# A change to a kernel

A Trainium2 kernel in raw Bass. Each change is traced through the code before it is run; then its result is given, and at the end why.

## The inputs

From the reference program:

~~~python
D_MODEL = 2048
BATCH = 1
SEQ = 256
DEPTH = 1
D_RNN = 2048
N_RNN_BLOCKS = 8
RNN_BLOCK = D_RNN // N_RNN_BLOCKS
CONV_WIDTH = 4
LRU_C = 8.0
N_Q_HEADS = 32
N_KV_HEADS = 4
HEAD_DIM = 64
Q_GROUP = N_Q_HEADS // N_KV_HEADS
WINDOW = 128
ATTN_BLOCK = 128
ROPE_THETA = 10000.0
D_FF = 4 * D_MODEL
RMS_EPS = 1e-6
NEG_INF = -1e30
IN_SPLITS = (D_RNN, D_RNN, N_Q_HEADS * HEAD_DIM, N_KV_HEADS * HEAD_DIM, N_KV_HEADS * HEAD_DIM, D_MODEL, D_MODEL)
IN_OFFSETS = tuple(int(o) for o in np.cumsum(IN_SPLITS)[:-1])
D_IN = int(sum(IN_SPLITS))
Q_CHUNK = 128
A_CONFIGS = ((128, 1), (512, 4), (2048, 16))
N_A_GROUPS = len(A_CONFIGS)
A_HEADS_PER_GROUP = 4
A_HEADS = N_A_GROUPS * A_HEADS_PER_GROUP
A_BLOCK = 128
B_HEADS = 8
MOBA_BLOCK = 256
MOBA_TOPK = 3
C_KV_HEADS = 3
C_GROUP = 4
C_HEADS = C_KV_HEADS * C_GROUP
CMP_STRIDE = 16
CMP_LEN = 2 * CMP_STRIDE
CMP_HIDDEN = 128
SLC_BLOCK = 64
SLC_TOPN = 16
WIN = 512
FORCE_SCORE = 1e9
N_HEADS = A_HEADS + B_HEADS + C_HEADS
def setup_inputs(seed=0):
    out = dict(first_inputs(seed))
    for name, value in second_inputs(seed + 1).items():
        if name != "x":
            out[name + "_2"] = value
    return out
def setup_inputs(seed=0):
    import zlib
    import numpy as np
    out = dict(_drawn_inputs(seed))
    spreads = {}
    factors = {'b_rg_a': 8.0,
     'b_rg_x': 8.0,
     'attn_sinks': 3.353,
     'norm_attn_2': 4.933,
     'conv_b_2': 6.184,
     'norm_mlp_2': 5.65}
    for name, (base, spread) in spreads.items():
        noise = np.random.default_rng([zlib.crc32(name.encode()), seed]).standard_normal(out[name].shape)
        drawn = base * np.exp(spread * noise) if base else spread * noise
        out[name] = __import__('jax').numpy.asarray(drawn.astype(out[name].dtype))
    for name, factor in factors.items():
        out[name] = (out[name] * factor).astype(out[name].dtype)
    return out
~~~

## The kernel

This version passes the check below. Parts that the changes do not touch are left out, as marked.

~~~python
from contextlib import ExitStack
import concourse.bass as bass
import numpy as np
from concourse import mybir
F32 = mybir.dt.float32
F32R = mybir.dt.float32r
I32 = mybir.dt.int32
ALU = mybir.AluOpType
ACT = mybir.ActivationFunctionType
AX = mybir.AxisListType
P = 128
S = 256
D = 2048
NC_D = D // P
EPS = 1e-6
HD = 64
# ... lines 17 to 19 left out
HALF = SUB // 2
# ... lines 21 to 40 left out
for _name, _n, _ in STREAM:
# ... lines 42 to 45 left out
N_PARAM = 0
# ... lines 47 to 57 left out
        self.eng, self.sem, self.base, self.i, self.per, self.k = eng, sem, 0, 0, 0, 0
# ... lines 59 to 85 left out
def program(nc, dram):
    with ExitStack() as ctx:
# ... lines 88 to 100 left out
        w_raw = place("w_raw", [P, 2, SUB * P])
# ... lines 102 to 104 left out
        h2 = place("h2", [P, NC_D, 2, S], F32R)
        h_hi, h_lo = h2[:, :, 0, :], h2[:, :, 1, :]
# ... lines 107 to 170 left out
        par = place("par", [P, N_PARAM])
        const = place("const", [P, N_CONST])
        ones = place("ones", [P, P])
# ... lines 174 to 197 left out
        bias_line = nc.dram_tensor("bias_line", (32, 512), F32, kind="Internal").ap()
        PS = ctx.enter_context(nc.psum_tensor("PS", [P, 8, 512], F32))
        def sem(name):
            return ctx.enter_context(nc.semaphore(name))
# ... lines 202 to 207 stand in the diff
        w_landed = [sem(f"w_landed{s}") for s in range(2)]
        hi_ready = sem("hi_ready")
        lo_ready = sem("lo_ready")
        half_done = sem("half_done")
# ... lines 212 to 222 left out
        raw_hi = sem("raw_hi")
        raw_lo = sem("raw_lo")
# ... lines 225 to 316 left out
        def units_done(u):
            return 4 + 2 * u + 2
        block = ctx.enter_context(nc.Block())
        @block.sync
# ... lines 321 to 328 stand in the diff
            def load(name, lo, hi, subs):
                with sp.Fori(lo, hi) as i:
                    for s in range(2):
                        load_unit(name, i, s, subs)
            def load_bias(buf, e, slot, head):
                base = bias_rows[head]
                for blk, (c0, n) in enumerate([(0, P), (P, S)]):
                    src = bass.AP(base.tensor, base.offset + (S - 1 - P * blk), [[511, P], [1, n]])
                    sp.dma_start(buf[:, slot, c0:c0 + n], src).then_inc(bias_landed[e], 16)
            bias_buf = [bias_a, bias_b]
            def load_biases(job0, head0, slots, t, e):
                sp.wait_ge(s2_read, job0 + 2 * t + e + 1)
                for g in range(slots):
# ... lines 342 to 351 stand in the diff
                if name == "MA":
                    sp.wait_ge(o1_free, 1 + NC_D)
                    sp.dma_start(table[:], dram["table"]).then_inc(late_landed, 16)
                if name == "A2":
                    sp.wait_ge(bias_stored, 512)
                    sp.wait_ge(std_ready, 5)
                    with sp.Fori(0, n // 2) as i:
# ... lines 359 to 377 left out
                elif name == "OA":
                    load_unit(name, 0, 0, subs)
                    with sp.Fori(0, 3) as t:
# ... lines 381 to 386 left out
            for g in range(4):
                own = slice(4 * g, 4 * g + 4)
                sp.wait_ge(x_new, 32 + 4 * g + 4)
                sp.dma_start(dram["out"][:, own, :], qy[:, own, :]).then_inc(out_stored, 16)
            sp.wait_ge(out_stored, 64)
        @block.gpsimd
        def _(pool):
            pool.sem_inc(ss_step, 2)
            pool.wait_ge(x_landed[3], 16)
            pool.dma_start(const[:], dram["const"]).then_inc(small_landed, 16)
            pool.dma_start(pos_i[:], dram["pos"].partition_broadcast(P)).then_inc(small_landed, 16)
            pool.dma_start(sinks[:], dram["sinks"].partition_broadcast(P)).then_inc(small_landed, 16)
# ... lines 399 to 417 left out
            pool.dma_start(mask1[:], dram["mask1"]).then_inc(mask1_landed, 16)
# ... lines 419 to 438 left out
            for norm in range(1, 4):
                if norm % 2:
                    add_squares(norm)
                elif norm == 2:
                    pool.wait_ge(line_stored, 64)
                    for hd in range(32):
                        pool.wait_ge(half_done, units_done(U0["DN0"] + 2 * hd))
# ... lines 446 to 450 left out
            pool.dma_start(cw1[:], dram["cw1"]).then_inc(consts2_landed, 16)
            pool.wait_ge(half_done, units_done(U0["C2"]))
            pool.dma_start(cw2[:], dram["cw2"]).then_inc(consts2_landed, 16)
            pool.dma_start(cpe[:], dram["cpe"]).then_inc(consts2_landed, 16)
            pool.wait_ge(bias_stored, 512)
            pool.dma_start(cmask[:], dram["cmask"]).then_inc(consts2_landed, 16)
# ... lines 457 to 467 left out
            for kv in range(KV_C):
                for uu in range(2):
# ... lines 470 to 475 left out
                    for half in range(2):
                        own, other = slice(HD * half, HD * half + HD), slice(HD - HD * half, P - HD * half)
                        pool.tensor_copy(q2s[own, 1, :], qk2[other, 20 + 2 * kv + uu, :]).then_inc(q2_swapped, 1)
# ... lines 479 to 520 left out
        def _(pe):
            pe.sem_inc(half_done, 4)
# ... lines 523 to 527 left out
            def half_unit(u, s, hf, n, bank, rhs, k0, start, stop, ready=None, wide=True, slot=None, order=None):
                if wide:
                    w0, w1 = ((slot if slot is not None else w2[:, 2 * s + hf])[:, part, :] for part in range(2))
                    pe.wait_ge(hi_ready, 2 * u + hf + 1)
                    for k in range(n):
                        if ready:
                            pe.wait_ge(ready[0], ready[1] + k0 + k + 1)
                        pe.matmul(PS[:, bank, :], w0[:, k * P:(k + 1) * P],
                                  rhs[:, k0 + k].rearrange("p a b -> p (a b)"), start=start and k == 0, stop=False)
                    pe.wait_ge(lo_ready, 4 + 2 * u + hf + 1)
                    for k in range(n):
                        mm = pe.matmul(PS[:, bank, S:2 * S], w1[:, k * P:(k + 1) * P],
                                       rhs[:, k0 + k, 0, :], start=False, stop=stop and k == n - 1)
                    mm.then_inc(half_done, 1)
                else:
                    pe.wait_ge(lo_ready, 4 + 2 * u + hf + 1)
                    order = list(order or range(n))
                    for k in order:
                        if ready:
                            pe.wait_ge(ready[0], ready[1] + k0 + k + 1)
                        w0, w1 = (w[:, 2 * s + hf, k * P:(k + 1) * P] for w in (w_hi, w_lo))
                        r = rhs[:, k0 + k]
                        last = stop and k == order[-1]
                        acc = PS[:, bank, 0:S]
                        pe.matmul(acc, w0, r[:, 0, :], start=start and k == order[0], stop=False)
                        pe.matmul(acc, w0, r[:, 1, :], start=False, stop=False)
# ... lines 554 to 566 stand in the diff
                        mm = pe.matmul(PS[:, bank, S:2 * S], w_lo[:, 2 * s + hf, k * P:(k + 1) * P],
                                       rhs[:, k0 + offs[hf] + k, 0, :], start=False, stop=stop and hf == 1 and k == n1 - 1)
                    mm.then_inc(half_done, 1)
            def first_pair(name, rhs, ready, norm, n_hi, bank):
                u, pair = U0[name], [(0, 0), (1, 1)]
                pe.wait_ge(acc_free, T0[name] + 2)
                def follow(k):
                    if norm is not None:
                        add_square(norm, k)
                    pe.wait_ge(ready[0], ready[1] + k + 1)
                def high(s, hf, k):
                    c = HALF * hf + k
                    pe.matmul(PS[:, bank + s, :], w_hi[:, 2 * s + hf, k * P:(k + 1) * P], rhs[:, c].rearrange("p a b -> p (a b)"),
                              start=c == 0, stop=False)
                def low_part(s, hf, k):
# ... lines 582 to 597 stand in the diff
                    follow(HALF + k)
                    for s in range(2):
                        high(s, 1, k)
                        mm = low_part(s, 1, k)
                mm.then_inc(half_done, 3)
            def first_three(name, rhs, ready, extra, banks):
                u = U0[name]
                pe.wait_ge(acc_free, T0[name] + 2)
                pe.wait_ge(hi_ready, 2 * u + 5)
                pe.wait_ge(lo_ready, 4 + 2 * u + 5)
                for hf in range(2):
                    if hf:
                        pe.wait_ge(hi_ready, 2 * u + 6)
                        pe.wait_ge(lo_ready, 4 + 2 * u + 6)
                    slots = [joint_place(extra, n, hf) for n in range(3)]
                    for k in range(HALF):
                        c = HALF * hf + k
                        pe.wait_ge(ready[0], ready[1] + c + 1)
# ... lines 616 to 620 left out
                    mm.then_inc(half_done, 5 if hf else 1)
            def product_three(name, n, rhs, ready, extra, banks, behind):
                u = U0[name]
                def unit(c, bank, evicted):
                    pe.wait_ge(acc_free, 2 + T0[name] + evicted)
                    half_unit(u + c, c % 2, 0, HALF, bank, rhs, 0, True, False)
                    half_unit(u + c, c % 2, 1, HALF, bank, rhs, HALF, False, True)
                first_three(name, rhs, ready, extra, banks)
# ... lines 629 to 632 left out
                for upto, then in behind:
# ... lines 634 to 638 left out
                    return
                with pe.Fori(done // 2, n // 2) as i:
                    for s in range(2):
                        pe.wait_ge(acc_free, T0[name] + 2 * i + s + 1)
# ... lines 643 to 655 stand in the diff
                            mid(i, s)
                        half_unit(u, s, 1, n1, s, rhs, n0, False, True, follow, wide)
                        if norm == 5 and follow:
# ... lines 659 to 668 stand in the diff
                    pair(i)
            def product2(name, n, rhs, ready, subs=SUB):
                n0, n1 = split_sizes(subs)
                def pair(i):
                    for s in range(2):
                        pe.wait_ge(acc_free, T0[name] + 2 * i + s + 1)
                        for part in range(2):
                            u = U0[name] + 4 * i + 2 * s + part
                            follow = ready if isinstance(i, int) and s == 0 else None
                            if follow:
                                half_unit(u, part, 0, n0, s, rhs, part * subs, part == 0, False, follow)
                                half_unit(u, part, 1, n1, s, rhs, part * subs + n0, False, part == 1, follow)
                            else:
                                whole_unit(u, part, n0, n1, s, rhs, part * subs, part == 0, part == 1)
# ... lines 683 to 685 left out
                if name == "DN1":
                    for k in range(2 * n - 8, 2 * n):
                        s, part = k // 2 % 2, k % 2
                        pe.wait_ge(acc_free, T0[name] + k // 2 + 1)
                        for hf in range(2):
                            half_unit(U0[name] + k, part, hf, HALF, s, rhs, HALF * (2 * part + hf), part + hf == 0, part + hf == 2,
                                      slot=turned(w3c, (k - 26) % 3, hf) if k > 24 else None)
            def pair_v(name, i, first, odd, mid=None):
# ... lines 694 to 699 left out
                for s in range(2):
                    if s and mid:
                        mid()
                    for hf in range(2):
                        pe.wait_ge(lo_ready, 4 + 2 * (U0[name] + 2 * i + s) + hf + 1)
                        for k in range(HALF // 2):
                            w0, w1 = (w[:, 2 * s + hf, k * S:(k + 1) * S] for w in (w_hi, w_lo))
                            c = HALF * s + HALF // 2 * hf + k
                            for th in range(2):
                                acc = PS[:, 5 * odd + th, 0:S]
                                a0, a1 = (a[:, c, th * P:(th + 1) * P] for a in (h_hi, h_lo))
# ... lines 711 to 713 left out
                        mm.then_inc(half_done, 1)
            def sum_features(norm):
                if norm in (0, 2, 4, 5):
# ... lines 717 to 719 left out
                    pe.matmul(PS[:, 7, 0:S], ones[:], sq_sum[:], start=True, stop=True).then_inc(sums_ready, 1)
                    if norm in (2, 5):
                        return
                    for th in range(2):
                        mm = pe.matmul(PS[:, 6, th:th + 1], sq_sum[:, th * P:(th + 1) * P], ones[:, 0:1], start=True, stop=True)
# ... lines 725 to 728 left out
                pe.matmul(PS[:, 7, 0:S], ones[:], sq_sum[:], start=True, stop=False)
                if norm == 1:
                    keep_busy(4, d_hi[:, 0, 0:P], d2[:, 0].rearrange("p a b -> p (a b)"))
                elif norm == 3:
                    keep_busy(4, u_hi[:, 0, 0:P], u2[:, 0].rearrange("p a b -> p (a b)"))
                pe.wait_ge(sq_ready, NC_D * (norm + 1))
                pe.matmul(PS[:, 7, 0:S], ones[:], tmp[1][:, 0:S], start=False, stop=True).then_inc(sums_ready, 1)
            def add_square(norm, c):
                if c == 0:
                    pe.wait_ge(std_ready, norm)
                    pe.wait_ge(ss_step, 2 + NC_D * norm)
                pe.wait_ge(sq_ready, NC_D * norm + c + 1)
                mm = pe.matmul(PS[:, 7, 0:S], ones[:], tmp[c % 2][:, 0:S], start=c == 0, stop=c == NC_D - 1)
                mm.then_inc(ss_step if c < NC_D - 1 else sums_ready, 1)
# ... lines 743 to 750 stand in the diff
                for hx in range(4):
                    s, hf = hx // 2, hx % 2
                    u = U0["RG"] + 2 * bh + s
                    pe.wait_ge(lo_ready, 4 + 2 * u + hf + 1)
# ... lines 755 to 765 left out
                    mm.then_inc(half_done, 1)
# ... lines 767 to 771 left out
            def rotate_mid(i, s):
                if not (isinstance(i, int) and s == 0):
                    rotate(2 * i + s - 1, 1 - s)
            product("Q", 18, h2, mid=rotate_mid, peel=True)
            rotate(17, 1)
            product("Y", 16, h2)
# ... lines 778 to 907 left out
            def scores_c(e):
                own, other = slice(HD * e, HD * e + HD), slice(HD - HD * e, P - HD * e)
# ... lines 910 to 1045 left out
            for h in range(NC_D // 2):
                pe.wait_ge(acc_free, T0["OB"] + max(1, 2 * h))
                pe.wait_ge(lo_ready, 4 + 2 * U0["OB"] + h + 1)
# ... lines 1049 to 1051 left out
                for n, (j, k) in enumerate(steps):
# ... lines 1053 to 1059 left out
                    mm = pe.matmul(acc, w1, h_hi[:, 6 + k, :], start=False, stop=k == SUB_B - 1)
                mm.then_inc(half_done, 1)
            for hx in range(2):
                product(f"FU{hx}", 44, f2, ready=None if hx else (h_ready, 4 + 2 * NC_D),
# ... lines 1064 to 1066 left out
        names = [n for n, _, _ in STREAM]
        subs_of = {n: k for n, _, k in STREAM}
        pairs_of = {n: k // 2 for n, k, _ in STREAM}
# ... lines 1070 to 1087 left out
                link.end(trips)
        @block.scalar
        def _(act):
            link = Link(act, act_link)
# ... lines 1092 to 1098 stand in the diff
                n, off = (n0, 0) if hf == 0 else (n1, n0)
                if hf == 0:
                    act.wait_ge(w_landed[s], 16 * pair + 16)
                act.wait_ge(half_done, 4 * pair + 2 * s + hf + 1)
                act.activation(w_hi[:, 2 * s + hf, 0:n * P], w_raw[:, s, off * P:(off + n) * P], ACT.Copy)\
                    .then_inc(hi_ready, 1)
# ... lines 1105 to 1113 left out
            def unit_part_hi(pair, s, hf, dst, done):
                act.wait_ge(w_landed[s], 16 * pair + 16)
                act.wait_ge(half_done, done)
                act.activation(dst, w_raw[:, s, hf * HALF * P:(hf + 1) * HALF * P], ACT.Copy).then_inc(hi_ready, 1)
# ... lines 1118 to 1132 left out
            def gain_hi(gain, behind):
                for i in range(NC_D // 2):
                    for c in (2 * i, 2 * i + 1):
                        act.wait_ge(x_new, n_x[0] + (2 * i + 2 if i else c + 1))
                        act.activation(h_hi[:, c, :], x[:, c, :], ACT.Identity, scale=pcol(gain, c)).then_inc(h_hi_ready, 1)
                    behind(i)
                n_x[0] += NC_D
            def wide_square(out, k):
                own = slice(4 * k, 4 * k + 4)
                act.activation(out[:, own, :], x[:, own, :], ACT.Square).then_inc(sq_ready, 4)
# ... lines 1143 to 1145 left out
            def branch_gain(gain, c):
                act.activation(qy[:, c, :], qy[:, c, :], ACT.Identity, scale=pcol(gain, c)).then_inc(gain_scaled, 1)
# ... lines 1148 to 1152 left out
            def round_h(gain):
                with act.Fori(0, NC_D // 4) as i:
                    for s in range(4):
                        c = 4 * i + s
                        act.wait_ge(hv_ready, n_hv[0] + c + 1)
                        act.activation(h_hi[:, c, :], tmp[(4, 5, 0, 1)[s]][:, 0:S], ACT.Identity, scale=pcol(gain, c))\
                            .then_inc(h_hi_ready, 1)
                n_hv[0] += NC_D
            def raw_high(k):
                act.wait_ge(x_landed[k], 16)
# ... lines 1163 to 1185 stand in the diff
                act.wait_ge(xr_ready, 2 + c + 1)
                act.activation(d_hi[:, c, :], xr[:, c, :], ACT.Copy).then_inc(xr_hi, 1)
            def x_lower(c, s):
                act.wait_ge(half_done, units_done(U0["X"] + c))
# ... lines 1190 to 1192 left out
            def tap(c, s):
                act.wait_ge(x_scaled, c + 1)
                act.activation(tmp[2 + s][:, 0:S], tmp[s][:, 3:3 + S], ACT.Identity, scale=pcol("conv_w", 4 * c + 3),
                               bias=pcol("conv_b", c)).then_inc(tap_ready, 1)
            def body(i):
                for s in range(2):
                    c, pair = 2 * i + s, U0["X"] // 2 + i
                    x_lower(c, s)
                    half_hi(pair + 1, s, 0, SUB)
                    conv_hi(c - 2)
# ... lines 1203 to 1208 stand in the diff
            act.activation(rstd_tok[:, 0:2], PS[:, 6, 0:2], ACT.Sqrt, bias=eps[:, 0:1], scale=1.0 / D).then_inc(tok_std, 1)
            x_lower(0, 0)
            x_lower(1, 1)
            half_hi(1, 1, 0, SUB)
# ... lines 1213 to 1223 left out
            for bh in range(2):
                for mat in range(2):
                    u, pair = U0["RG"] + 2 * bh + mat, U0["RG"] // 2 + bh
                    for hf in range(2):
                        act.wait_ge(half_done, 4 + 2 * u + hf + 1)
                        for t in range(4):
                            c = 8 * bh + 4 * hf + t
                            bank = 2 + 2 * hf + t // 2
                            ins = act.activation(gates[:, 16 * mat + c, :], PS[:, bank, t % 2 * S:(t % 2 + 1) * S],
                                                 ACT.Sigmoid, bias=pcol("b_rg_x" if mat else "b_rg_a", c))
# ... lines 1234 to 1241 left out
            def rope_in(c, s):
                act.wait_ge(half_done, units_done(U0["Q"] + c))
# ... lines 1244 to 1264 left out
            def y_lower(c, s):
                act.wait_ge(half_done, units_done(U0["Y"] + c))
# ... lines 1267 to 1296 left out
            act.wait_ge(half_done, units_done(U0["V"] + 1))
# ... lines 1298 to 1330 left out
            def body(i, n):
                for s in range(2):
# ... lines 1333 to 1337 left out
                    act.activation(h_hi[:, c, :], qy[:, c, :], ACT.Copy).then_inc(ya_hi, 1)
# ... lines 1339 to 1473 left out
            def values(name, i, odd, col, n=SUB, mid=None):
# ... lines 1475 to 1478 left out
                act.wait_ge(half_done, units_done(U0[name] + 2 * i + 1))
# ... lines 1480 to 1603 left out
            for h in range(NC_D // 2 + 1):
                if h < NC_D // 2:
                    next_hi(U0["OB"] // 2 + h // 4, h // 2 % 2, SUB, h % 2)
                if h:
                    act.wait_ge(acc_free, 2 + T0["OB"] + 2 * h)
                    for c in (2 * h - 2, 2 * h - 1):
                        act.activation(f_hi[:, c, :], x[:, c, :], ACT.Identity, scale=pcol("norm_mlp_2", c)).then_inc(h_hi_ready, 1)
                    if h % 2 == 0:
                        own = slice(2 * h - 4, 2 * h)
                        act.activation(x_sq[:, own, :], x[:, own, :], ACT.Square).then_inc(sq_ready, 4)
            n_sq[0] += NC_D
            n_v = 0
            for hx in range(2):
                name = f"FU{hx}"
                def low_copy(i, s):
                    act.wait_ge(half_done, units_done(U0[name] + 2 * i + s))
# ... lines 1620 to 1645 left out
                if hx == 0:
                    def body(i, n):
                        for s in range(2):
                            pair = U0["FD0"] // 2 + 2 * i + s
                            if not isinstance(i, int) or i + s:
# ... lines 1651 to 1653 left out
                else:
                    act.preload_act_table(ACT.Sqrt)
                    def body(i, n):
                        for s in range(2):
                            pair = U0["FD1"] // 2 + 2 * i + s
                            if not isinstance(i, int) or i + s:
# ... lines 1660 to 1662 left out
                            act.activation(qy[:, 2 * i + s, :], x[:, 2 * i + s, :], ACT.Identity,
                                           scale=pcol("norm_final_2", 2 * i + s)).then_inc(out_scaled, 1)
# ... lines 1665 to 1668 left out
        def _(dve):
            link = Link(dve, dve_link)
            tt, ts, stt = dve.tensor_tensor, dve.tensor_scalar, dve.scalar_tensor_tensor
            dve.memset(ones[:], 1.0)
            dve.memset(eps[:], EPS)
            for credit, n in [(lo_ready, 4), (xr_ready, 2), (lru_pre, 2), (rope_done, 2), (yr_ready, 2), (s1_read, 2),
                              (o1_free, 1), (s2_read, 2), (o2_free, 1), (u_ready, 2), (h_ready, 4)]:
                dve.sem_inc(credit, n)
# ... lines 1677 to 1682 stand in the diff
            tt(lam[:, 1, :], lam[:, 0, :], lm, ALU.min).then_inc(lam_exp_in, 1)
            def half_lo(pair, s, hf, subs):
                n0, n1 = split_sizes(subs)
                n, off = (n0, 0) if hf == 0 else (n1, n0)
                slot = 2 * s + hf
                dve.wait_ge(hi_ready, 4 * pair + 2 * s + hf + 1)
                tt(w_lo[:, slot, 0:n * P], w_raw[:, s, off * P:(off + n) * P],
                   w_hi[:, slot, 0:n * P].bitcast(F32), ALU.subtract).then_inc(lo_ready, 1)
# ... lines 1691 to 1705 left out
            def normalise(gain, mid=None):
# ... lines 1707 to 1712 left out
                def lo(p, b):
                    for s in range(2):
                        c = 2 * p + s
                        dve.wait_ge(h_hi_ready, n_h[0] + c + 1)
                        stt(h_lo[:, c, :], tmp[bufs[b] + s][:, 0:S], pcol(gain, c), h_hi[:, c, :].bitcast(F32),
                            ALU.mult, ALU.subtract).then_inc(h_ready, 1)
# ... lines 1719 to 1738 left out
            def add_branch(next_gain=None):
                inverse_deviation()
                def scaled(p):
                    dve.wait_ge(gain_scaled, n_b[0] + 2 * p + 2)
                    own = bass.ds(2 * p, 2)
                    tt(qy[:, own, :], qy[:, own, :], rstd_twice, ALU.mult).then_inc(branch_scaled, 2)
                def add(p):
                    dve.wait_ge(branch_scaled, n_b[0] + 2 * p + 2)
                    own = bass.ds(2 * p, 2)
                    tt(x[:, own, :], x[:, own, :], qy[:, own, :], ALU.add).then_inc(x_new, 2)
# ... lines 1749 to 1760 left out
                else:
# ... lines 1762 to 1767 left out
                    gain_lo(0, h_lo, h_hi, next_gain)
                    add(1)
                    gain_lo(1, h_lo, h_hi, next_gain)
# ... lines 1771 to 1780 left out
                    n_h[0] += NC_D
                if not next_gain:
                    with dve.Fori(0, NC_D // 2 - 1) as p:
                        scaled(p + 1)
# ... lines 1785 to 1803 stand in the diff
            link(tt(x_sq[:, 0:4, :], x_sq[:, 0:4, :], x_sq[:, 4:8, :], ALU.add))
            dve.wait_ge(sq_ready, 12)
            link(tt(x_sq[:, 0:4, :], x_sq[:, 0:4, :], x_sq[:, 8:12, :], ALU.add))
            dve.wait_ge(sq_ready, 16)
# ... lines 1808 to 1810 left out
            def conv_lo(c):
                dve.wait_ge(xr_hi, c + 1)
                tt(d_lo[:, c, :], xr[:, c, :], d_hi[:, c, :].bitcast(F32), ALU.subtract).then_inc(xr_lo, 1)
            def join_halves(c, s):
                dve.wait_ge(x_low, c + 1)
                pad = tmp[s][:, 3:3 + S]
                bank = s if not isinstance(c, int) or c > 1 else 2 + s
# ... lines 1818 to 1822 left out
            def conv_w(c, k):
                return pcol("conv_w", 4 * c + k)
            def body(i):
                for s in range(2):
# ... lines 1827 to 1830 left out
                    tap2 = link.mark(stt(t2, pad[:, 2:2 + S], conv_w(c - 1, 2), t2, ALU.mult, ALU.add))
# ... lines 1832 to 1834 left out
                    tap1 = link.mark(stt(t2, pad[:, 1:1 + S], conv_w(c - 1, 1), t2, ALU.mult, ALU.add))
# ... lines 1836 to 1838 left out
                    stt(xr[:, c - 1, :], pad[:, 0:S], conv_w(c - 1, 0), t2, ALU.mult, ALU.add).then_inc(xr_ready, 1)
# ... lines 1840 to 1854 left out
            stt(xr[:, 0, :], tmp[0][:, 0:S], conv_w(0, 0), tmp[2][:, 0:S], ALU.mult, ALU.add).then_inc(xr_ready, 1)
# ... lines 1856 to 1866 left out
            stt(xr[:, 15, :], tmp[1][:, 0:S], conv_w(15, 0), last_t, ALU.mult, ALU.add).then_inc(xr_ready, 1)
# ... lines 1868 to 1912 left out
            def log_decay(c):
                r = gates[:, c, :]
                stt(r, r, sp8[:, bass.ds(c, 1)], is_reset[:], ALU.mult, ALU.add).then_inc(lru_log, 1)
            def gated_x(c):
                tt(gates[:, NC_D + c, :], gates[:, NC_D + c, :], xr[:, c, :], ALU.mult)
            def decay(c, s):
                dve.wait_ge(lru_act, c + 1)
                stt(gates[:, c, :], a_sq[:, c, :], 1.0, tmp[4 + s][:, 0:S], ALU.add, ALU.mult).then_inc(lru_pre, 1)
# ... lines 1921 to 1968 left out
            def y_part(c, s):
                dve.wait_ge(y_hi, c + 1)
                tt(d_lo[:, c, :], tmp[4 + s][:, 0:S], d_hi[:, c, :].bitcast(F32), ALU.subtract).then_inc(y_lo, 1)
# ... lines 1972 to 2044 left out
            for gp in range(2):
                def body(i):
                    tile = 8 * gp + i
                    pair = U0["G"] // 2 + tile
                    def gate(e):
                        dve.wait_ge(half_done, units_done(U0["G"] + 2 * tile + e))
# ... lines 2051 to 2070 left out
            def scale_gates(p):
                dve.wait_ge(acc_free, 2 + T0["MR"])
                own = bass.ds(2 * p, 2)
                tt(gates[:, own, :], gates[:, own, :], windows(rstd_g, 0, P, 0, [[0, 2], [1, S]]), ALU.mult)                    .then_inc(gate_scaled, 2)
            scale_gates(0)
            def body(i, n):
                for s in range(2):
# ... lines 2078 to 2082 left out
                    tt(h_lo[:, c, :], qy[:, c, :], h_hi[:, c, :].bitcast(F32), ALU.subtract).then_inc(ya_lo, 1)
                    dve.wait_ge(sg_ready, c + 1)
                    dve.wait_ge(half_done, units_done(U0["MR"] + c))
# ... lines 2086 to 2089 left out
            def mix_part(c, s):
                dve.wait_ge(mix_hi, c + 1)
                tt(d_lo[:, c, :], tmp[4 + s][:, 0:S], d_hi[:, c, :].bitcast(F32), ALU.subtract).then_inc(mix_lo, 1)
            def body(i, n):
                for s in range(2):
# ... lines 2095 to 2099 left out
                    dve.wait_ge(half_done, units_done(U0["MA"] + c))
# ... lines 2101 to 2110 left out
            def body(i, n):
                for s in range(2):
                    c = 2 * i + s
                    next_lo(U0["O"] // 2 + i, s, n)
                    dve.wait_ge(half_done, units_done(U0["O"] + c))
# ... lines 2116 to 2118 left out
            def joint_lo(name, c, hf, extra):
                pair, s = U0[name] // 2 + c // 2, c % 2
                hi, lo = (joint_place(extra, c, hf)[:, part, :] for part in range(2))
                dve.wait_ge(hi_ready, 4 * pair + 2 * s + hf + 1)
                tt(lo, w_raw[:, s, hf * HALF * P:(hf + 1) * HALF * P], hi.bitcast(F32), ALU.subtract).then_inc(lo_ready, 1)
            def last_of_o(c):
                dve.wait_ge(half_done, units_done(U0["O"] + c))
# ... lines 2126 to 2140 left out
            for hx in range(2):
                def up_part(c, s):
                    dve.wait_ge(u_hi_ready, n_u + c + 1)
                    tt(u_lo[:, c, :], tmp[4 + s][:, 0:S], u_hi[:, c, :].bitcast(F32), ALU.subtract).then_inc(u_ready, 1)
                def merge_up(c, s, bank):
                    dve.wait_ge(half_done, units_done(U0[f"UP{hx}"] + c))
                    merge(tmp[s][:, 0:S], bank).then_inc(acc_free, 1)
                def relu_square(c, s):
                    dve.wait_ge(acc_free, 2 + T0[f"UP{hx}"] + c + 1)
                    stt(tmp[4 + s][:, 0:S], tmp[s][:, 0:S], 0.0, tmp[s][:, 0:S], ALU.max, ALU.mult).then_inc(relu_ready, 1)
# ... lines 2151 to 2162 left out
                if hx == 0:
                    pair = U0["UP0"] // 2
                    joint_lo("UP0", 3, 0, (w3u, w4u))
                    dve.wait_ge(half_done, units_done(U0["UP0"] + 2))
# ... lines 2167 to 2199 left out
                def body(i, n):
                    for s in range(2):
# ... lines 2202 to 2205 left out
                        dve.wait_ge(half_done, units_done(2 * pair + 1))
# ... lines 2207 to 2219 left out
                for c in range(12, NC_D):
# ... lines 2221 to 2224 left out
                    dve.wait_ge(half_done, units_done(2 * pair + 1))
# ... lines 2226 to 2236 left out
            def project(name, i, s, n, out):
                next_lo(U0[name] // 2 + i, s, n)
                dve.wait_ge(half_done, units_done(U0[name] + 2 * i + s))
                merge(out, s).then_inc(acc_free, 1)
            def merge_c2(c, bank):
                dve.wait_ge(half_done, units_done(U0["C2"] + c))
# ... lines 2243 to 2250 left out
            dve.wait_ge(half_done, units_done(U0["C2"] + 2))
# ... lines 2252 to 2337 left out
            def tile_c(t, more):
                for e in range(2):
# ... lines 2340 to 2346 left out
                    dve.wait_ge(half_done, units_done(U0["A2"] + k))
# ... lines 2348 to 2354 left out
            dve.wait_ge(half_done, units_done(U0["B2"] + 6))
# ... lines 2356 to 2396 left out
            def join(name, c, bank):
                dve.wait_ge(half_done, 4 + 2 * U0[name] + c + 1)
# ... lines 2399 to 2414 left out
            def out_b(t):
                dve.wait_ge(o2_hi, 12 + t + 1)
                out_lo(h_lo[:, 6 + t, :], h_hi[:, 6 + t, :], 7, 0).then_inc(o2_free, 1)
# ... lines 2418 to 2443 left out
            for h in range(NC_D // 2):
                next_lo(U0["OB"] // 2 + h // 4, h // 2 % 2, SUB, h % 2)
                dve.wait_ge(half_done, 4 + 2 * U0["OB"] + h + 1)
                own = slice(2 * h, 2 * h + 2)
                tt(x[:, own, :], PS[:, 2 * (h % 2):2 * (h % 2) + 2, 0:S], x[:, own, :], ALU.add).then_inc(acc_free, 2)
# ... lines 2449 to 2461 left out
            def join_x(name):
                def body(i, n):
                    for s in range(2):
# ... lines 2465 to 2469 left out
                        dve.wait_ge(half_done, units_done(2 * pair + 1))
# ... lines 2471 to 2474 left out
            for hx in range(2):
# ... lines 2476 to 2479 left out
                def hidden_lo(i):
                    dve.wait_ge(u_hi_ready, 2 * FF1_H + n_v + i + 1)
                    tt(u_lo[:, i, :], tmp[2][:, 0:S], u_hi[:, i, :].bitcast(F32), ALU.subtract).then_inc(u_ready, 1)
# ... lines 2483 to 2518 left out
            for g in range(4):
                own = slice(4 * g, 4 * g + 4)
                tt(qy[:, own, :], qy[:, own, :], windows(tmp[3], 0, P, 0, [[0, 4], [1, S]]), ALU.mult).then_inc(x_new, 4)
# ... lines 2522 to 2534 left out
def kernel(**inputs):
# ... lines 2536 to 2611 left out
    dram = {k: nc.dram_tensor(f"in_{k}", v.shape, mybir.dt.from_np(v.dtype), kind="ExternalInput").ap()
            for k, v in arrays.items()}
    dram["out"] = nc.dram_tensor("out", (P, NC_D, S), F32, kind="ExternalOutput").ap()
# ... lines 2615 to 2618 left out
~~~

## The check

Each version is built for the chip and then run in the instruction-level simulator with its race detector on. The run must end, and the outputs must be finite and agree with the reference within bounds. A version can fail by a data race, a semaphore race, a deadlock, NaN or inf, wrong values, a read of memory that it has not written, or a refusal by the build. The simulator fills memory that was never written with NaN and refuses most reads of bytes that still belong to an earlier tile. The race detector takes semaphore waits and drains, with what follows from them, as order. Queue order serves between TensorE's matmuls and transposes, except in the row-tile case below; on another engine it does not order a compute instruction's write after an earlier compute instruction's read, whatever the distance. It also counts as data races, when nothing orders them, two engines on one PSUM bank and 32-partition quadrant, reads included; two matmuls from different row tiles of one tiling mode into one bank and quadrant; and two Pool instructions in which different Q7 cores both read or both write the same 16 partitions, the cores being counted from each operand's start partition. A wait on an engine's compute instruction covers its earlier compute instructions. Most reads of SBUF or PSUM bytes last written under another tensor's name are refused, padding included.

## Change 1, to the kernel above

~~~diff
--- before.py
+++ after.py
@@ -202,6 +202,8 @@
         def pcol(name, c, width=1):
             return par[:, bass.ds(PARAM_COLS[name] + c, width)]
         par_landed = sem("par_landed")
+        gain_landed = sem("gain_landed")
+        w_first = [sem(f"w_first{s}") for s in range(2)]
         small_landed = sem("small_landed")
         x_landed = [sem(f"x_landed{k}") for k in range(4)]
         late_landed = sem("late_landed")
@@ -321,8 +323,17 @@
         def _(sp):
             def load_x(k):
                 sp.dma_start(x[:, 4 * k:4 * k + 4, :], dram["xt"][:, 4 * k:4 * k + 4, :]).then_inc(x_landed[k], 16)
+            def load_first(s, hf):
+                own = slice(hf * HALF * P, (hf + 1) * HALF * P)
+                sp.dma_start(w_raw[:, s, own], dram["w_X"][s][:, own]).then_inc((w_landed if hf else w_first)[s], 16)
             load_x(0)
+            load_first(0, 0)
             load_x(1)
+            load_first(1, 0)
+            load_first(0, 1)
+            load_first(1, 1)
+            load_x(2)
+            load_x(3)
             def load_unit(name, i, s, subs):
                 sp.wait_ge(lo_ready, 2 * U0[name] + 2 + 4 * i + 2 * s)
                 sp.dma_start(w_raw[:, s, 0:subs * P], dram["w_" + name][2 * i + s]).then_inc(w_landed[s], 16)
@@ -342,10 +353,6 @@
                     load_bias(bias_buf[e], e, g, head0 + 4 * g + 2 * t + e)
             for name, n, subs in STREAM:
                 if name == "X":
-                    for s in range(2):
-                        sp.dma_start(w_raw[:, s, :], dram["w_X"][s]).then_inc(w_landed[s], 16)
-                    load_x(2)
-                    load_x(3)
                     sp.wait_ge(lo_ready, 4 + 3)
                     load(name, 1, n // 2, subs)
                     continue
@@ -554,13 +561,15 @@
                         mm = pe.matmul(acc, w1, r[:, 0, :], start=False, stop=last)
                     if stop or len(order) == n:
                         mm.then_inc(half_done, 1)
-            def whole_unit(u, s, n0, n1, bank, rhs, k0, start, stop):
+            def whole_unit(u, s, n0, n1, bank, rhs, k0, start, stop, between=None):
                 sizes, offs = (n0, n1), (0, n0)
                 for hf in range(2):
                     pe.wait_ge(hi_ready, 2 * u + hf + 1)
                     for k in range(sizes[hf]):
                         pe.matmul(PS[:, bank, :], w_hi[:, 2 * s + hf, k * P:(k + 1) * P],
                                   rhs[:, k0 + offs[hf] + k].rearrange("p a b -> p (a b)"), start=start and hf + k == 0, stop=False)
+                if between:
+                    between()
                 for hf in range(2):
                     pe.wait_ge(lo_ready, 4 + 2 * u + hf + 1)
                     for k in range(sizes[hf]):
@@ -582,16 +591,17 @@
                     c = HALF * hf + k
                     return pe.matmul(PS[:, bank + s, S:2 * S], w_lo[:, 2 * s + hf, k * P:(k + 1) * P], rhs[:, c, 0, :],
                                      start=False, stop=c == NC_D - 1)
-                pe.wait_ge(hi_ready, 2 * u + n_hi)
-                for k in range(HALF):
-                    follow(k)
-                    for s in range(2):
+                for s in range(2):
+                    pe.wait_ge(hi_ready, 2 * u + s + 1)
+                    for k in range(HALF):
+                        if s == 0:
+                            follow(k)
                         high(s, 0, k)
-                pe.wait_ge(lo_ready, 4 + 2 * u + n_hi)
-                for s in range(2):
+                    pe.wait_ge(lo_ready, 4 + 2 * u + s + 1)
                     for k in range(HALF):
                         mm = low_part(s, 0, k)
-                mm.then_inc(half_done, 1)
+                    if s == 0:
+                        mm.then_inc(half_done, 1)
                 pe.wait_ge(hi_ready, 2 * u + 4)
                 pe.wait_ge(lo_ready, 4 + 2 * u + 4)
                 for k in range(HALF):
@@ -643,13 +653,13 @@
                         whole_unit(u + 2 * i + s, s, HALF, HALF, s, rhs, 0, True, True)
             def product(name, n, rhs, mid=None, peel=False, subs=SUB, ready=None, norm=None, first=0, wide=True, joint=0, behind=None, bank=0):
                 n0, n1 = split_sizes(subs)
-                def pair(i, fresh=False):
+                def pair(i, fresh=False, between=None):
                     for s in range(2):
                         u = U0[name] + 2 * i + s
                         follow = ready if isinstance(i, int) and s == 0 else None
                         pe.wait_ge(acc_free, T0[name] + 2 * i + s + (0 if norm == 5 and follow else 1) - 2 * fresh)
                         if mid is None and not follow:
-                            whole_unit(u, s, n0, n1, s, rhs, 0, True, True)
+                            whole_unit(u, s, n0, n1, s, rhs, 0, True, True, between if s == 0 else None)
                             continue
                         half_unit(u, s, 0, n0, s, rhs, 0, True, False, follow, wide)
                         if mid is not None:
@@ -659,10 +669,8 @@
                             sum_features(norm)
                 if joint:
                     first_pair(name, rhs, ready, norm, n_hi=joint, bank=bank)
-                    if behind:
-                        behind()
                     if bank:
-                        pair(1, fresh=True)
+                        pair(1, fresh=True, between=behind)
                 elif peel or ready:
                     pair(0)
                 with pe.Fori(2 if bank else 1 if peel or ready else first, n // 2) as i:
@@ -743,8 +751,8 @@
             def keep_busy(n, a, b):
                 for _ in range(n):
                     pe.matmul(PS[:, 6, :], a, b, start=True, stop=True)
-            pe.wait_ge(raw_lo, 1)
-            keep_busy(20, h_hi[:, 0, 0:P], h2[:, 0].rearrange("p a b -> p (a b)"))
+            for _ in range(20):
+                pe.matmul(PS[:, 6, 0:P], ones[:], ones[:], start=True, stop=True)
             product("X", 16, h2, ready=(raw_lo, 0), behind=lambda: sum_features(0), joint=2, bank=2)
             with pe.Fori(0, 2) as bh:
                 pe.wait_ge(xr_lo, 8 * bh + 8)
@@ -1092,7 +1100,8 @@
             act.sem_inc(acc_free, 2)
             act.sem_inc(rg_evac, 2)
             act.sem_inc(pt1_ready, 2)
-            act.dma_start(par[:], dram["par"]).then_inc(par_landed, 16)
+            act.dma_start(par[:, 0:NC_D], dram["par"][:, 0:NC_D]).then_inc(gain_landed, 16)
+            act.dma_start(par[:, NC_D:N_PARAM], dram["par"][:, NC_D:N_PARAM]).then_inc(par_landed, 16)
             act.wait_ge(setup_done, 1)
             def half_hi(pair, s, hf, subs):
                 n0, n1 = split_sizes(subs)
@@ -1163,23 +1172,23 @@
                 for c in range(4 * k, 4 * k + 4):
                     act.activation(h_hi[:, c, :], x[:, c, :], ACT.Identity, scale=pcol("norm_mix_pre", c)).then_inc(raw_hi, 1)
             def first_weights_hi(s, hf):
-                act.wait_ge(w_landed[s], 16)
+                act.wait_ge((w_landed if hf else w_first)[s], 16)
                 act.activation(w_hi[:, 2 * s + hf, :], w_raw[:, s, hf * HALF * P:(hf + 1) * HALF * P], ACT.Copy)\
                     .then_inc(hi_ready, 1)
             def x_square(k):
                 own = slice(4 * k, 4 * k + 4)
                 act.activation(x_sq[:, own, :], x[:, own, :], ACT.Square).then_inc(sq_ready, 4)
             act.preload_act_table(ACT.Sqrt)
-            act.wait_ge(par_landed, 16)
+            act.wait_ge(gain_landed, 16)
             raw_high(0)
+            first_weights_hi(0, 0)
             raw_high(1)
-            first_weights_hi(0, 0)
-            x_square(0)
             for s, hf in ((1, 0), (0, 1), (1, 1)):
                 first_weights_hi(s, hf)
             raw_high(2)
             raw_high(3)
-            for k in range(1, 4):
+            act.wait_ge(par_landed, 16)
+            for k in range(3):
                 x_square(k)
             n_sq[0] += NC_D
             def conv_hi(c):
@@ -1203,6 +1212,7 @@
                     half_hi(pair + 1, s, 1, SUB)
                     tap(c, s)
             half_hi(1, 0, 0, SUB)
+            x_square(3)
             half_hi(1, 0, 1, SUB)
             deviation()
             act.wait_ge(tok_sums, 1)
@@ -1677,6 +1687,13 @@
             link(dve.memset(tmp[0][:, 0:3], 0.0))
             link(dve.memset(tmp[1][:, 0:3], 0.0))
             dve.sem_inc(setup_done, 1)
+            def raw_lower(c):
+                dve.wait_ge(raw_hi, c + 1)
+                stt(h_lo[:, c, :], x[:, c, :], pcol("norm_mix_pre", c), h_hi[:, c, :].bitcast(F32),
+                    ALU.mult, ALU.subtract).then_inc(raw_lo, 1)
+            dve.wait_ge(gain_landed, 16)
+            for c in range(4):
+                raw_lower(c)
             dve.wait_ge(par_landed, 16)
             lm = pcol("lru_lambda", 0, NC_D)
             link(ts(lam[:, 0, :], lm, -1.0, None, ALU.mult))
@@ -1785,19 +1802,15 @@
                         add(p)
                     add(NC_D // 2 - 1)
                 n_b[0] += NC_D
-            def raw_lower(c):
-                dve.wait_ge(raw_hi, c + 1)
-                stt(h_lo[:, c, :], x[:, c, :], pcol("norm_mix_pre", c), h_hi[:, c, :].bitcast(F32),
-                    ALU.mult, ALU.subtract).then_inc(raw_lo, 1)
             def first_weights(s, hf):
                 dve.wait_ge(hi_ready, 2 * hf + s + 1)
                 tt(w_lo[:, 2 * s + hf, :], w_raw[:, s, hf * HALF * P:(hf + 1) * HALF * P],
                    w_hi[:, 2 * s + hf, :].bitcast(F32), ALU.subtract).then_inc(lo_ready, 1)
-            for c in range(8):
+            first_weights(0, 0)
+            for c in range(4, 8):
                 raw_lower(c)
-            for hf in range(2):
-                for s in range(2):
-                    first_weights(s, hf)
+            for s, hf in ((1, 0), (0, 1), (1, 1)):
+                first_weights(s, hf)
             for c in range(8, NC_D):
                 raw_lower(c)
             dve.wait_ge(sq_ready, 8)
~~~

### Trace

1. Hunks in order.
 - Semaphores: `gain_landed` and `w_first[0..1]` are added.
 - SP: the first X weights go as four half loads of `w_raw[:, s, own]`, on `w_first[s]` for hf 0 and `w_landed[s]` for hf 1; `load_x(2)` and `load_x(3)` follow, and the old loads inside `if name == "X"` go.
 - PE `whole_unit`: a `between` callback sits between its high and low passes.
 - PE `first_pair`: the first half runs s by s, and the first `half_done` increment comes after s=0.
 - `product`/`pair`: `behind` moves into unit s=0 of pair 1.
 - Warm-up: 20 matmuls of `ones` by `ones` into `PS[:, 6, 0:P]`, with the wait on `raw_lo` gone.
 - ACT: `par` lands in two pieces; the first weight copies, `raw_high` and `x_square` are reordered; `x_square(3)` goes after `half_hi(1, 0, 0, SUB)`.
 - DVE: four `raw_lower` calls move ahead of the `par_landed` wait, and `first_weights` is interleaved with the rest.

2. Half loads. HALF is 8, so `own` is columns 0:1024 or 1024:2048, which together fill the 2048 columns of `w_raw[:, s]`. `first_weights_hi(s, 0)` waits `w_first[s]` at 16 and reads 0:1024. hf 1 waits `w_landed[s]` at 16 and reads 1024:2048. Each wait can be met by one DMA only. The Trainium skill says that only the full 16 means all data landed, and asks for one semaphore per in-flight slot; both hold here. Later waits `16 * pair + 16` ask 32 for pair 1: one first-half-1 load plus one `load_unit` gives 32. The counts close.

3. Refilling `w_raw`. `sp.wait_ge(lo_ready, 4 + 3)` precedes the pair 1 load into slot 0. The credit is 4. The DVE order is (0,0), (1,0), (0,1), (1,1), so 7 means both halves of s=0 have been subtracted. For s=1, `load_unit` asks 0+2+4+2 = 8, which means all four (taking U0["X"] as 0, as `half_hi(1, ...)` and the literal waits imply). `hi_ready` comes in the same order: ACT does (0,0), `raw_high(1)`, then (1,0), (0,1), (1,1). DVE's `2 * hf + s + 1` gives 1, 2, 3, 4. No early overwrite.

4. The `par` split. Does column range 0:16 hold `norm_mix_pre`? `PARAM_COLS` is filled in lines 47 to 57, which are left out; that choice cannot be confirmed. Given that layout, ACT's `raw_high` and DVE's `raw_lower` both wait `gain_landed` at 16, DVE waits `par_landed` before `lru_lambda`, and ACT waits `par_landed` before any `tap`. The two DMAs write disjoint columns.

5. DVE's early `raw_lower`. `dve.wait_ge(raw_hi, c + 1)` for c = 0..3 needs `raw_high(0)`, which needs `setup_done`, `gain_landed` and `x_landed[0]`. `dve.sem_inc(setup_done, 1)` is before the block, so no cycle. `x` is ordered through ACT's wait on `x_landed`, and `h_hi` through `raw_hi`. `raw_lower(4..7)` needs `raw_high(1)`, which follows ACT's first weight copy and waits on nothing from DVE. `raw_lo` still rises in c order.

6. `first_pair` for X, with u = 0. s=0 waits `hi_ready` 1, follows `raw_lo` 1 to 8, then waits `lo_ready` 5: `w_hi[0]` and `w_lo[0]` are ready. `half_done` goes from 4 to 5. s=1 waits 2 and 6: slot 2, which is (1,0). Then come 4 and 8 for the second halves, `raw_lo` 9 to 16, and the last matmul adds 3, to 8. The total is still 4.
 Does 5 release anything too soon? `half_hi(1, 0, 0)` waits 4+0+0+1 = 5 and overwrites slot 0, whose high and low matmuls both precede that increment. `half_hi(1, 0, 1)` asks 6, and s=1 asks 7 and 8, which only the +3 reaches. Safe; bank 2 finishes its columns under bank 2's own start, and bank 3 likewise.

7. Can the waits of `first_pair` misfit another product? `n_hi` is now unused: s=1 waits the second conversion, which is right only when (1,0) is second. The X call passes `joint=2` and its ACT order is printed. Whether another product passes a different `joint` lies in omitted calls, so nothing printed turns this into a fault.

8. `between`. Pair 1 with `fresh` asks `acc_free` T0+1 and T0+2, which the two credits meet for T0 = 0. Unit 2 writes bank 0 after `hi_ready` 5 and 6. These need `half_hi(1, 0, 0)` and `half_hi(1, 0, 1)`, both before `deviation()` on ACT. Then `sum_features(0)` writes banks 7 and 6, which are other zero regions, so bank 0's open group keeps its bits. The low pass follows in bank 0.
 Is there a cycle? `sum_features` needs DVE's sum, DVE needs `sq_ready` 16, and that needs `x_square(3)`, after `half_hi(1, 0, 0)`, which needs `half_done` 5 and the pair 1 load. The 5 needs only `raw_lo` 8 and `lo_ready` 5. DVE issues all its `raw_lower` and `first_weights` before its `sq_ready` waits. `half_hi(1, 0, 1)` needs 8, which needs `raw_lo` 16, also issued before them. `raw_high(3)` precedes every `x_square`. The chain runs forward.
 The low pass asks `lo_ready` 9 and 10 from DVE, and the sums do not wait on that pass. A DVE wait on the deviation is therefore met first.

9. Squares. `x_square(0..2)` gives 12 and `x_square(3)` gives 16. DVE uses 4:8 after 8, 8:12 after 12 and 12:16 after 16. The blocks match. Only the last moves, and `x` is not rewritten before DVE's sums.

10. Warm-up. Who writes `ones` before PE reads it? `dve.memset(ones[:], 1.0)`. The removed `pe.wait_ge(raw_lo, 1)` did order this, since the increment of a DVE compute instruction covers DVE's earlier compute instructions. What remains on PE before the warm-up is `pe.sem_inc(half_done, 4)` and lines 523 to 527, left out. ACT's `act.wait_ge(setup_done, 1)` shows a start-up gate that stands after the memsets; whether PE carries the same gate in those five lines is not printed. If it does, `ones` is covered. The printed lines establish neither the gate nor its absence.
 The operands are legal: `ones` is F32 and already a stationary operand in `sum_features`. The output is 128 columns of bank 6, and `PS[:, 6, th:th + 1]` later restarts there with `start=True` on the same engine. No other engine reads bank 6 before `tok_sums`.

11. Weighing. Weights, halves, counts, squares and the moved sums close with numbers. Two matters depend on omitted lines: PE's start-up gate before reading `ones` (a data race if absent), and other `joint` callers. The riskiest new access is the warm-up read of `ones`; the likely cover is the `setup_done` gate. The removed data wait with no printed replacement lowers confidence, but no printed line shows a failure. The forecast is a pass.

Verdict before the run: it passes the check (chance of passing: 66 in 100).

### Result

The version deadlocked.

~~~text
DeadlockException: Deadlock detected!
simulate(): machine quiescent with 43 timeline(s) still parked — deadlock:
  core 0 I-1002: parked on SemWait { wait: SyncWait { sync_type: semaphore, id: 161, ant_name: Some("yr_ready"), wait_mode: sem_ge_imm, wait_value: Some(18), wait_reg: None }, receive_overhead_ns: 8 }
  core 0 I-12150: parked on SemWait { wait: SyncWait { sync_type: semaphore, id: 122, ant_name: Some("std_ready"), wait_mode: sem_ge_imm, wait_value: Some(1), wait_reg: None }, receive_overhead_ns: 7 }
  core 0 I-16104: parked on SemWait { wait: SyncWait { sync_type: semaphore, id: 113, ant_name: Some("lo_ready"), wait_mode: sem_ge_reg, wait_value: None, wait_reg: Some("SP_tmp_151") }, receive_overhead_ns: 0 }
  core 0 I-1659: parked on SemWait { wait: SyncWait { sync_type: semaphore, id: 112, ant_name: Some("hi_ready"), wait_mode: sem_ge_imm, wait_value: Some(7), wait_reg: None }, receive_overhead_ns: 29 }
[cut]
~~~

## Trying a fix

Apart from the register name `SP_tmp_151`, the cut message names no engines. `hi_ready` 7 fits PE at unit 3, its first half; `std_ready` 1 likely is DVE, `yr_ready` 18 and SP's register wait on `lo_ready` likely follow. `pair(1, fresh=True, between=behind)` receives an int `i`, and X passes `ready`, so at s=0 `follow` is set and `half_unit` runs. Only `whole_unit` takes `between`, and s=1 passes None. Hence `sum_features(0)` is never emitted: ACT likely stays in `deviation()` with `hi_ready` at 6, before conversion 7. Step 8 assumed the call. Unit 2 must take `whole_unit`; its `raw_lo` counts were waited for in `first_pair`, so this keeps the intended place. A `behind` without `bank` is dropped likewise. Also closed: the unused `n_hi`, and the warm-up's unprinted gate.

~~~diff
--- before.py
+++ after.py
@@ -593,10 +593,10 @@
                                      start=False, stop=c == NC_D - 1)
                 for s in range(2):
-                    pe.wait_ge(hi_ready, 2 * u + s + 1)
+                    pe.wait_ge(hi_ready, 2 * u + (n_hi if s else 1))
                     for k in range(HALF):
                         if s == 0:
                             follow(k)
                         high(s, 0, k)
-                    pe.wait_ge(lo_ready, 4 + 2 * u + s + 1)
+                    pe.wait_ge(lo_ready, 4 + 2 * u + (n_hi if s else 1))
                     for k in range(HALF):
                         mm = low_part(s, 0, k)
@@ -657,5 +657,5 @@
                     for s in range(2):
                         u = U0[name] + 2 * i + s
-                        follow = ready if isinstance(i, int) and s == 0 else None
+                        follow = ready if isinstance(i, int) and s == 0 and not between else None
                         pe.wait_ge(acc_free, T0[name] + 2 * i + s + (0 if norm == 5 and follow else 1) - 2 * fresh)
                         if mid is None and not follow:
@@ -672,4 +672,6 @@
                     if bank:
                         pair(1, fresh=True, between=behind)
+                    elif behind:
+                        behind()
                 elif peel or ready:
                     pair(0)
@@ -752,4 +754,5 @@
                 for _ in range(n):
                     pe.matmul(PS[:, 6, :], a, b, start=True, stop=True)
+            pe.wait_ge(setup_done, 1)
             for _ in range(20):
                 pe.matmul(PS[:, 6, 0:P], ones[:], ones[:], start=True, stop=True)
~~~

Unit 2 now runs its high pass, then `sum_features(0)`, then its low pass. The sums need `x_square(3)`, which ACT issues before the sixth conversion, so `deviation()` can proceed and conversion 7 follows. `whole_unit` still adds two to `half_done`, and bank 0 stays apart from banks 6 and 7. The `n_hi` waits leave X at 1 and 2. Omitted callers, the split `par` columns and a later hidden fault remain the risks. Chance of passing: 77 in 100.

The patched version passed the check.

The run bears out that the skipped `sum_features(0)` was the fault. It has to be issued before PE waits for `hi_ready` 7; unit 2 is where the patch puts it, not the only possible place. The patched version was not run on a chip. It cures the deadlock and keeps the callback between the two passes. The `elif behind`, `n_hi` and `setup_done` hunks guard against left-out callers and start-up lines. No run tested them alone, so none is shown to be needed. The last may add order that is already there.

## Why change 1 failed

The rule comes from the code: a wait needs an increment that some emitted instruction makes. `sum_features` carries the `.then_inc(sums_ready, 1)`, and a callback that no taken branch calls emits neither. Before the change, `behind()` stood directly after `first_pair`, outside `pair`, so the path that unit 2 took did not matter. The line in which ACT waits for `sums_ready` is left out; that ACT stops in `deviation()` is inferred from the waits on `hi_ready` 7 and `std_ready` 1 and from the printed order of ACT's calls. The missing instructions would hang a chip too; the Trainium skill on debugging hangs lists unsatisfiable waits as a cause.

The trace in hindsight. Step 8 went wrong. It evaluated `acc_free` for `pair(1, fresh=True, between=behind)` but not the line above, `follow = ready if isinstance(i, int) and s == 0 else None`, and so took `whole_unit` for granted. Its "The chain runs forward", its claim that a DVE wait on the deviation is met first, and step 11's claim that the moved sums close fall with it. So do step 1's "`behind` moves into unit s=0 of pair 1" and step 11's "no printed line shows a failure", since the lines that skip the callback are printed.

Step 9's "Only the last moves" is false too: `x_square(0)` moves from before the last three `first_weights_hi` calls to after `raw_high(3)` and the wait on `par_landed`. The order of the squares and their counts stay, so this plays no part in the deadlock. Step 11's count of two matters that depend on omitted lines leaves out the parameter layout of step 4, which is a third.

Step 7's question about other `joint` callers and step 10's about `ones` are not this fault. The patched version puts a wait on each, and its pass does not show whether either was needed.

To carry over. When a direct call becomes a callback passed down through a branching helper, evaluate the branch conditions with the actual arguments of each call, and confirm that some taken path invokes it before checking its waits and banks.
